# A change to a kernel

A Trainium2 kernel in raw Bass. Each change is traced through the code before it is run; then its result is given, and at the end why.

## The inputs

From the reference program:

~~~python
D_MODEL = 1024
BATCH = 1
SEQ = 256
DEPTH = 2
HEAD_DIM = 64
H_GDN = (3 * D_MODEL) // (8 * HEAD_DIM)
H_MOBA = D_MODEL // (4 * HEAD_DIM)
H_MLSTM = D_MODEL // HEAD_DIM - H_GDN - H_MOBA
W_GDN = H_GDN * HEAD_DIM
W_MOBA = H_MOBA * HEAD_DIM
W_MLSTM = H_MLSTM * HEAD_DIM
MIX_WIDTH = W_GDN + W_MOBA + W_MLSTM
CONV_WIDTH = 4
GDN_CHUNK = 64
MLSTM_CHUNK = 64
MOBA_BLOCK = 256
MOBA_TOPK = 3
MOBA_Q_BLOCK = 128
D_FF = 2816
N_SUB = 3
ALPHA = (2 * DEPTH) ** 0.25
BETA_INIT = (8 * DEPTH) ** -0.25
ADA_INIT = 0.1
LN_EPS = 1e-5
NORM_EPS = 1e-6
IN_SIZES = [3 * W_GDN, H_GDN, H_GDN, W_GDN,
            3 * W_MOBA,
            2 * W_MLSTM, W_MLSTM, H_MLSTM, H_MLSTM, W_MLSTM]
IN_SPLITS = [int(s) for s in np.cumsum(IN_SIZES)[:-1]]
D_IN = int(sum(IN_SIZES))
GRID_W = 64
CTX_LEN = 256
N_MIXERS = 4
Q_BLOCK = 128
ROPE_BASE = 10000.0
EPS = 1e-6
F32 = jnp.float32
MLA_HEADS = 16
MLA_Q_RANK = 384
MLA_KV_RANK = 256
MLA_NOPE = 64
MLA_ROPE = 32
MLA_V = 64
GLA_HEADS = 4
def setup_inputs(seed=0):
    out = dict(first_inputs(seed))
    for name, value in second_inputs(seed + 1).items():
        if name != "x":
            out[name + "_2"] = value
    return out
def setup_inputs(seed=0):
    import zlib
    import numpy as np
    out = dict(_drawn_inputs(seed))
    spreads = {}
    factors = {'ada_b': 3.015,
     'gdn_norm': 8.0,
     'mlstm_i_bias': 8.0,
     'mlstm_norm': 7.971,
     'ada_b_2': 2.808,
     'norm_g_2': 2.798,
     'mla_q_norm_2': 8.0,
     'mla_w_uq_2': 3.043,
     'mla_kv_norm_2': 8.0,
     'gla_b_gf_2': 7.374,
     'gla_b_gb_2': 8.0,
     'gla_o_norm_2': 5.885}
    for name, (base, spread) in spreads.items():
        noise = np.random.default_rng([zlib.crc32(name.encode()), seed]).standard_normal(out[name].shape)
        drawn = base * np.exp(spread * noise) if base else spread * noise
        out[name] = __import__('jax').numpy.asarray(drawn.astype(out[name].dtype))
    for name, factor in factors.items():
        out[name] = (out[name] * factor).astype(out[name].dtype)
    return out
~~~

## The kernel

This version passes the check below. Parts that the changes do not touch are left out, as marked.

~~~python
from contextlib import ExitStack
import numpy as np
import concourse.bass as bass
from concourse import mybir
ALU = mybir.AluOpType
ACT = mybir.ActivationFunctionType
AX = mybir.AxisListType
F32 = mybir.dt.float32
F32R = mybir.dt.float32r
P = 128
T = 256
D = 1024
KT = D // P
DEPTH = 2
FF = 2816
FT = FF // P
ALPHA = (2 * DEPTH) ** 0.25
LN_EPS, EPS = 1e-5, 1e-6
NEG = -1e30
CHUNK = 2048
RING = 5
SPLIT = 3
LEVELS = [1, 2, 4, 8, 16, 32, 64]
HD = 64
QS = HD ** -0.5
MLA_H, MLA_DK = 16, 96
MLA_SCALE = MLA_DK ** -0.5
GLA_H, GLA_SCALE = 4, P ** -0.5
GDN0, GA0, GB0, GZ0 = 0, 1152, 1158, 1164
MOBA0, MLQK0, MLV0, MLI0, MLF0, MLO0 = 1548, 2316, 3084, 3468, 3474, 3480
WIN_TILES = ([GDN0 + P * i for i in range(9)] + [GZ0 + P * i for i in range(3)] + [MOBA0 + P * i for i in range(4)]
             + [MLQK0 + P * i for i in range(6)] + [MLO0 + P * i for i in range(3)])
WIN_ORDER = [12] + list(range(12)) + [13, 14, 15]
ROW_A, ROW_B, ROW_I, ROW_F = 0, 32, 64, 96
COLS = {}
# ... lines 36 to 42 left out
NCOLS = _at
TAB = {}
# ... lines 45 to 49 left out
NTAB = _at
WK = 18944
QKV, MQK, VT, ROWS, COLT, SCR = 0, 3840, 4864, 6144, 7424, 7680
class Steps:
    def __init__(self, semaphore, found):
        self.semaphore, self.found, self.count = semaphore, found, 0
    def named(self, *key):
        self.count += 1
        if key:
            assert key not in self.found, key
            self.found[key] = (self.semaphore.name, self.count)
def build(nc, stream, cols_in, tab_in, wg_in, xt_in, ct_in, out, marks):
    found, order = {}, []
    with ExitStack() as ctx:
        def sb(name, shape, dtype=F32):
            return ctx.enter_context(nc.sbuf_tensor(name, shape, dtype))
        def sem(name):
            return ctx.enter_context(nc.semaphore(name))
# ... lines 68 to 70 left out
        low = nc.alloc_sbuf_tensor_at("low", [P, RING, CHUNK], F32R, offset=ring_at)
        res = sb("res", [P, KT, 2 * T])
        xs = sb("xs", [P, KT, 2, 2 * T], F32R)
        xhi, xlo = xs[:, :, 0, :], xs[:, :, 1, :]
        whi = sb("whi", [P, SPLIT, CHUNK], F32R)
        tab = sb("tab", [P, NTAB])
        cols = sb("cols", [P, NCOLS])
        wk = sb("wk", [P, WK])
        sc = sb("sc", [P, 24])
        mod = sb("mod", [P, 2, 48])
        aux = sb("aux", [P, 2, 32])
        small = sb("small", [P, 48])
        PS = ctx.enter_context(nc.psum_tensor("ps", [P, 8, 512], F32))
        tensor_done, scalar_done = sem("tensor_done"), sem("scalar_done")
        vector_done, gpsimd_done = sem("vector_done"), sem("gpsimd_done")
        signals = {"tensor_done": tensor_done, "scalar_done": scalar_done, "vector_done": vector_done, "gpsimd_done": gpsimd_done}
        params_in = sem("params_in")
        tokens_in = sem("tokens_in")
        gates_in = sem("gates_in")
        out_stored = sem("out_stored")
        landed = [sem(f"chunk_landed_{i}") for i in range(RING)]
        def step(*key):
            return marks[key][1] if marks else 1
        def step_of(*key):
            return (signals[marks[key][0]], marks[key][1]) if marks else (vector_done, 1)
        def bank(b, lo=0, hi=512):
            return PS[:, b, lo:hi]
        def banks(b, n):
            return PS[:, :, :].rearrange("p b n -> p (b n)")[:, b * 512:b * 512 + n]
        def W(at, n):
            return wk[:, at:at + n]
        def table(name, lo=0, n=None):
            a, m = TAB[name]
            return tab[:, a + lo:a + lo + (m - lo if n is None else n)]
        def col(name, i=0, n=1):
            a, _ = COLS[name]
            return cols[:, a + i:a + i + n]
        def tiles(ap, n):
            return ap.rearrange("p (t n) -> p t n", n=n)
        def over(ap, k):
            return ap.unsqueeze(1).to_broadcast([ap.shape[0], k, ap.shape[1]])
        def each(ap, n):
            return ap.unsqueeze(2).to_broadcast([ap.shape[0], ap.shape[1], n])
# ... lines 114 to 117 left out
        XS = slice(T, 2 * T)
        CS = slice(0, T)
# ... lines 120 to 126 left out
        mqk = tiles(W(MQK, 1024), 256)
        zg, og = res[:, 0:3, CS], res[:, 3:6, CS]
        vt = tiles(W(VT, 1280), 640)
        r_cs, r_rw, r_max, r_nm, r_beta = [W(ROWS + 256 * i, 256) for i in range(5)]
# ... lines 131 to 134 left out
        g0 = SCR + 7680
        g_kb = tiles(W(g0, 768), 256)
        g_eg, g_kg, g_qd, g_kd = [tiles(W(g0 + 768 + 384 * i, 384), 128) for i in range(4)]
        g_ekd = g_kd
        g_vb = qkv[:, 6:9]
        g_vbt = tiles(W(g0 + 2304, 768), 384)
        g_kdt = W(g0 + 3072, 384)
        g_vn = tiles(W(QKV + 1536, 768), 384)
        g_r1, g_s = W(g0, 384), W(g0 + 384, 192)
        o_sq, o_rstd, o_tmp = W(SCR, 768), W(SCR + 1536, 768), W(SCR + 3072, 768)
        m_s, m_pt = W(SCR, 2048), W(SCR + 2048, 2048)
# ... lines 146 to 172 left out
        a_ato = [W(512 * d, 512) for d in range(2)]
        a_st = tiles(W(5120, 2048), 256)
        a_qd = [a_b[d][0] for d in range(2)]
        a_e = [W(13312 + 1024 * i, 1024) for i in range(2)]
        a_m = [W(15360 + 1024 * i, 1024) for i in range(2)]
        a_kd, a_kdt = a_e, a_m
        a_o = W(13312, 2048)
        a_rs = tab[:, TAB["neg_t"][0]:TAB["neg_t"][0] + 1024]
        a_sq = W(15360, 2048)
        GATE, SPLIT_MODS = 8, (2, 5)
        def mixer_ada(m):
            return {0: 0, 1: 1, 3: 2, 4: 3, 6: 4, 7: 5, 9: 6, 10: 7} if m in SPLIT_MODS else {i: i for i in range(12)}
        def late_ada(m, p):
            return GATE + p // 2 if m in SPLIT_MODS and p % 2 and p < 8 else None
        def mod_area(m, ch):
            return 12800 if m == 7 else 0 if m not in SPLIT_MODS else g0 if ch < GATE else 4096
        def mod_acc(m, ch):
            n = 512 if m < 6 else 1024
            return tiles(W(mod_area(m, ch) + n * (ch % 2), n), 256)
        def mod_prod(m, ch):
            return W(mod_area(m, ch) + (1024 if m < 6 else 2048), 2048)
        def by_gpsimd(m, ch):
            if m == 0:
                return []
            if m == 7:
                return [1] if ch % 2 else []
            return [1] if m == 6 else [0]
        block = ctx.enter_context(nc.Block())
        @block.tensor
        def _(eng):
            done = Steps(tensor_done, found)
            last = [None]
            splits = [0]
            x = (xhi, xlo)
            def mm(o, l, r, start, stop, free=False):
                last[0] = nc.tensor.matmul(o, l, r, start=start, stop=stop, skip_group_check=free)
            def turn(o, i, k=128):
                last[0] = nc.tensor.transpose(o, i, ident[0:k, 0:k])
            def row_tile(parity):
                if parity:
                    last[0].then_inc(tensor_done, 1)
                    done.named()
                    eng.wait_ge(tensor_done, done.count)
            def take(*tag):
                n, i = len(order), splits[0]
                order.append(tag)
                splits[0] += 1
                found["chunk_no", i] = ("", n)
                found[("split_no",) + tag] = ("", i)
                eng.wait_ge(vector_done, step("split", i))
                return whi[:, i % SPLIT, :], low[:, n % RING, :]
            def release():
                last[0].then_inc(tensor_done, 1)
                done.named("used", splits[0] - 1)
                found["chunk", found["chunk_no", splits[0] - 1][1]] = found["used", splits[0] - 1]
            def both(w, n):
                return [tiles(part, n) for part in w]
            def mm3(o, l, r, at_l, at_r, start, stop, free=False):
                mm(o, l[0][at_l], r[0][at_r], start, False, free)
                mm(o, l[0][at_l], r[1][at_r], False, False, free)
                mm(o, l[1][at_l], r[0][at_r], False, stop, free)
            def take_plain(*tag):
                n = len(order)
                order.append(tag)
                eng.wait_ge(landed[n % RING], 16 * (n // RING + 1))
                return ring[:, n % RING, :]
            def release_plain():
                last[0].then_inc(tensor_done, 1)
                done.named("chunk", len(order) - 1)
            def leave(*tag):
                found[("chunk_no",) + tag] = ("", len(order))
                order.append(tag)
            def mod_cols(m, ch):
                eng.wait_ge(gpsimd_done, step("modsum", m, ch))
                n = 1 if m < 6 else 2
                if ch == 0 and m:
                    eng.wait_ge(vector_done, step("mod", m - 1))
                late = 32 if m in SPLIT_MODS and ch >= GATE else 0
                for t in range(2):
                    for i in range(n):
                        c = (2 * ch + t) * n + i + late
                        mm(bank(7, c, c + 1), mod_acc(m, ch)[:, 2 * i, P * t:P * t + P], ones[:, 0:1], True, True)
                last[0].then_inc(tensor_done, 1)
                done.named("modcol", m, ch)
                if ch == 11:
                    found["modps", m] = found["modcol", m, ch]
            def ffn(l, f):
                m = 3 * l + 2 * f
                eng.wait_ge(vector_done, step("xm", m, 0))
                for p in range(12):
                    if p < FT // 2:
                        for j in (2 * p, 2 * p + 1):
                            w = both(take("w13", l, f, j), 256)
                            b = 4 + j % 3
                            if j >= 3:
                                eng.wait_ge(vector_done, step("h", m, j - 3))
                            for half in range(2):
                                for k in range(KT):
                                    if j == 0 and half == 0 and k == 4:
                                        eng.wait_ge(vector_done, step("xm", m))
                                    mm3(bank(b, 256 * half, 256 * half + 256), w, x, np.s_[:, k, P * half:P * half + P],
                                        np.s_[:, k, XS], k == 0, k == KT - 1)
                            release()
                            found["ab", m, j] = found["used", splits[0] - 1]
                            if j % 2 == 0 and late_ada(m, p):
                                leave("ada", m, late_ada(m, p))
                    if p >= 1:
                        w = both(take("w2", l, f, p - 1), D)
                        for i in range(2):
                            j = 2 * p - 2 + i
                            eng.wait_ge(vector_done, step("h", m, j))
                            for t in range(KT):
                                mm3(bank(t // 2, 256 * (t % 2), 256 * (t % 2) + 256), w, (ff_hhi[j % 4], ff_hlo[j % 4]),
                                    np.s_[:, i, P * t:P * t + P], np.s_[:, :], j == 0 and t % 2 == 0, j == FT - 1, free=True)
                            if i:
                                release()
                                found["down", m, j] = found["down", m, j - 1] = found["used", splits[0] - 1]
                    leave("ada", m + 1, p)
                    if p and late_ada(m, p - 1):
                        mod_cols(m, late_ada(m, p - 1))
                    if p:
                        mod_cols(m + 1, p - 1)
                found["acc", m] = found["down", m, FT - 1]
            def norm_sums(m):
                for t in range(KT):
                    eng.wait_ge(vector_done, step("res", m, t))
                    mm(bank(4, 0, 256), ones, tiles(ff_res, 256)[:, t], t == 0, t == KT - 1)
                last[0].then_inc(tensor_done, 1)
# ... lines 301 to 308 left out
            def mixer(l):
# ... lines 310 to 369 left out
                def head(ap, h, c=None):
                    a = ap[64 * (h % 2):64 * (h % 2) + 64, h // 2, :]
                    return a if c is None else a[:, P * c:P * c + P]
                K, Q = qkv[:, 3:6], qkv[:, 0:3]
# ... lines 374 to 422 left out
                def tt(h, c):
                    return g_tt[:, P * (2 * h + c):P * (2 * h + c) + P]
# ... lines 425 to 435 left out
                S = tiles(g_s, 64)
# ... lines 437 to 532 left out
            def rms(m):
                for t in range(KT):
                    eng.wait_ge(scalar_done, step("sq2", m, t // 4))
                    mm(bank(6), ones, tiles(sq2, 512)[:, t], t == 0, t == KT - 1)
                last[0].then_inc(tensor_done, 1)
                done.named("ms2", m)
# ... lines 539 to 610 left out
                def scores(h):
                    eng.wait_ge(vector_done, step("q_read", h))
                    if h:
                        eng.wait_ge(scalar_done, step("exp2", h - 1))
                    for t in range(2):
                        mm(bank(2, 256 * t, 256 * t + 256), q_h[h % 2][0:96, P * t:P * t + P], k_h[0:96, h % 8, CS], True, True)
                    for t in range(2):
                        mm(bank(3 + t), q_h[h % 2][0:96, T + P * t:T + P * t + P], k_h[0:96, h % 8, :], True, True)
                    last[0].then_inc(tensor_done, 1)
                    done.named("s2", h)
# ... lines 621 to 670 left out
            def gla():
# ... lines 672 to 778 left out
                for ch in range(4):
                    w = both(take("wout2", 1, ch), 256)
                    for t in range(2):
                        n = 2 * ch + t
                        for k in range(KT):
                            mm3(bank(4 + ch, 256 * t, 256 * t + 256), w, x, np.s_[:, k, P * t:P * t + P], np.s_[:, k, XS], k == 0, k == KT - 1)
                    release()
                    found["y2", m, ch] = found["used", splits[0] - 1]
                for t in range(KT):
                    eng.wait_ge(scalar_done, step("fsq"))
                    mm(bank(0, 0, 256), ones, tiles(ff_sq, 256)[:, t], t == 0, t == KT - 1)
                last[0].then_inc(tensor_done, 1)
                done.named("fsum")
            eng.wait_ge(params_in, 32)
            for ch in range(12):
                leave("ada", 0, ch)
                mod_cols(0, ch)
            for l in range(DEPTH):
                ffn(l, 0)
                norm_sums(3 * l)
                mixer(l)
                norm_sums(3 * l + 1)
                ffn(l, 1)
                norm_sums(3 * l + 2)
            mla()
            gla()
        @block.sync
        def _(eng):
            eng.dma_start(cols[:, :], cols_in).then_inc(params_in, 16)
            eng.dma_start(tab[:, :], tab_in).then_inc(params_in, 16)
            eng.dma_start(res[:, :, XS], xt_in.rearrange("(k p) t -> p k t", p=P)).then_inc(tokens_in, 16)
            mid = found["chunk_no", found["split_no", "w13", 1, 1, 4][1]][1]
            wg_after = found["chunk_no", found["split_no", "gla_in", 0][1]][1] if marks else -1
            for n in range(stream.shape[0]):
                if n >= RING:
                    eng.wait_ge(*step_of("chunk", n - RING))
                    if marks and ("chunk_too", n - RING) in marks:
                        eng.wait_ge(*step_of("chunk_too", n - RING))
                eng.dma_start(ring[:, n % RING, :], stream[n]).then_inc(landed[n % RING], 16)
                if n == wg_after:
                    eng.wait_ge(vector_done, step("q_read", MLA_H - 1))
                    eng.dma_start(wg, wg_in).then_inc(gates_in, 16)
                if n == mid:
                    eng.wait_ge(vector_done, step("lh", 4))
                    eng.dma_start(res[:, :, CS], ct_in.rearrange("(k p) t -> p k t", p=P)).then_inc(tokens_in, 16)
            eng.wait_ge(vector_done, step("final"))
            eng.dma_start(out.rearrange("(k p) t -> p k t", p=P), tiles(ff_cen, 256)).then_inc(out_stored, 16)
            eng.wait_ge(out_stored, 16)
        @block.scalar
        def _(eng):
            done = Steps(scalar_done, found)
            def act(o, i, f, *key, **kw):
                done.named(*key)
                return nc.scalar.activation(o, i, f, **kw)
            splits = [0]
            def split_to(i):
                while splits[0] <= i and ("chunk_no", splits[0]) in found:
                    i0 = splits[0]
                    n = found["chunk_no", i0][1]
                    eng.wait_ge(landed[n % RING], 16 * (n // RING + 1))
                    if i0 >= SPLIT:
                        eng.wait_ge(tensor_done, step("used", i0 - SPLIT))
                    act(whi[:, i0 % SPLIT, :], ring[:, n % RING, :], ACT.Copy, "hi", i0).then_inc(scalar_done, 1)
                    splits[0] += 1
            def split_no(*tag):
                return found[("split_no",) + tag][1]
            def rsqrt(ap, *key):
                eng.wait_ge(scalar_done, done.count)
                act(ap, ap, ACT.Ln).then_inc(scalar_done, 1)
                eng.wait_ge(scalar_done, done.count)
                act(ap, ap, ACT.Exp, *key, scale=-0.5).then_inc(scalar_done, 1)
            def affine(m, o, i, scale, bias, kts, *key):
                for t in kts:
                    act(o[:, t], i[:, t], ACT.Identity, *(key if t == kts[-1] else ()),
                        scale=scale[:, t:t + 1], bias=bias[:, t:t + 1]).then_inc(scalar_done, 1)
            def modulate():
                m, x = 0, aux[:, 0, :]
                eng.wait_ge(vector_done, step("aux", m))
                x3 = tiles(xt, 256)
                affine(m, x3, res[:, :, XS], x[:, 0:8], mod[:, 0, 0:8], range(0, 4), "xm_a", m)
                for half in range(2):
                    ts_ = slice(4 * half, 4 * half + 4)
                    eng.wait_ge(scalar_done, done.count)
                    if half:
                        eng.wait_ge(vector_done, step("xm_d", m))
                    act(xhi[:, ts_, XS], x3[:, ts_], ACT.Copy, "xh", m, half).then_inc(scalar_done, 1)
            def norm(m, last):
                split_to(last + 2)
# ... lines 867 to 883 left out
            def ffn(l, f):
                m = 3 * l + 2 * f
                if m == 0:
                    modulate()
                eng.wait_ge(scalar_done, done.count)
                act(tiles(ff_ax, 256), res[:, :, XS], ACT.Copy, "ax", m, scale=ALPHA).then_inc(scalar_done, 1)
                for j in range(FT):
                    split_to(split_no("w13", l, f, j) + 1)
                    eng.wait_ge(tensor_done, step("ab", m, j))
                    if j >= 2:
                        eng.wait_ge(vector_done, step("h", m, j - 2))
                    act(ff_sil[j % 2], bank(4 + j % 3, 0, 256), ACT.Silu, "sil", m, j).then_inc(scalar_done, 1)
                    split_to(split_no("w13", l, f, j) + 2)
                norm(m, split_no("w2", l, f, FT // 2 - 1))
            def mixer(l):
# ... lines 899 to 992 left out
                eng.wait_ge(scalar_done, done.count)
                act(tiles(ff_ax, 256), res[:, :, XS], ACT.Copy, "ax", m, scale=ALPHA).then_inc(scalar_done, 1)
                norm(m, split_no("wout", l, 3))
            def rms(m):
                if m == 6:
                    eng.wait_ge(tokens_in, 32)
                if m == 6:
                    eng.wait_ge(tensor_done, step("acc", 5))
                else:
                    eng.wait_ge(vector_done, step("o_read", 7))
                for half in range(2):
# ... lines 1004 to 1006 left out
                    else:
                        eng.wait_ge(scalar_done, step("normed", 5))
                    act(tiles(sq2, 512)[:, 4 * half:4 * half + 4], res[:, 4 * half:4 * half + 4, :], ACT.Square, "sq2", m, half).then_inc(scalar_done, 1)
                eng.wait_ge(vector_done, step("ms2e", m))
                rsqrt(rs2[:, 0:512], "rs2", m)
# ... lines 1012 to 1021 left out
                eng.wait_ge(vector_done, step("xm_d", m))
                act(xhi[:, :, XS], x3[:, :, XS], ACT.Copy, "xh", m, 1).then_inc(scalar_done, 1)
            def mla():
                m = 6
# ... lines 1026 to 1071 left out
            def pt_copy(h):
                eng.wait_ge(tensor_done, step("pt", h))
                act(pt_h[:, 0:1024], banks(5, 1024), ACT.Copy, "pt_a", h).then_inc(scalar_done, 1)
            def gla():
                m = 7
                rms(m)
                eng.wait_ge(tensor_done, step("y2", 6, 7))
                for n in range(1, 17):
                    split_to(split_no("gla_in", n // 2) + 2)
                    eng.wait_ge(tensor_done, step("in2", m, n))
                    if n < 5:
                        act(a_k[0][:, n - 1], bank(n % 6, 0, 256), ACT.Copy).then_inc(scalar_done, 1)
                        act(a_k[1][:, n - 1], bank(n % 6, 256, 512), ACT.Copy, "in2_read", m, n).then_inc(scalar_done, 1)
                    elif n < 9:
                        act(a_q[:, n - 5], bank(n % 6, 0, 256), ACT.Copy, "in2_read", m, n, scale=GLA_SCALE).then_inc(scalar_done, 1)
                    else:
                        act(a_gate[:, n - 9], bank(n % 6, 0, 256), ACT.Silu, "in2_read", m, n).then_inc(scalar_done, 1)
                for ch in range(4):
                    split_to(split_no("gla_v", ch) + 2)
                split_to(split_no("gla_v", 3) + 2)
                for d in range(2):
                    eng.wait_ge(vector_done, step("gab", d))
                    eng.wait_ge(scalar_done, done.count)
                    act(a_ab, a_ab, ACT.Exp, scale=-1.0).then_inc(scalar_done, 1)
                    eng.wait_ge(scalar_done, done.count)
                    act(a_ab, a_ab, ACT.Ln, "gln", d, bias=1.0).then_inc(scalar_done, 1)
                for d in range(2):
                    eng.wait_ge(vector_done, step("cum", d))
                    eng.wait_ge(vector_done, step("cum", 1))
                    e = 255 if d == 0 else 0
                    for h in range(4):
                        act(tiles(a_kd[d], 256)[:, h], a_b[d][0][:, h], ACT.Exp, *(("ekc", d) if h == 3 else ()),
                            scale=-1.0, bias=a_b[d][0][:, h, e:e + 1]).then_inc(scalar_done, 1)
                    eng.wait_ge(scalar_done, done.count)
                    act(a_qd[d], a_b[d][1], ACT.Exp, "eqd", d).then_inc(scalar_done, 1)
                for d in range(2):
                    eng.wait_ge(tensor_done, step("akdt", d))
                    act(a_kdt[d], banks(4 * d, 1024), ACT.Copy, "akdts", d).then_inc(scalar_done, 1)
                for d in range(2):
                    eng.wait_ge(tensor_done, step("ast", d))
                    eng.wait_ge(tensor_done, step("ast", 1))
                    act(a_st[:, 4 * d:4 * d + 4, :], tiles(banks(2 + 4 * d, 1024), 256), ACT.Copy, "ast_read", d).then_inc(scalar_done, 1)
                n = 0
                for li in range(8):
                    for d in range(2):
                        eng.wait_ge(vector_done, step("dif", n))
                        act(a_e[n % 2], a_e[n % 2], ACT.Exp, "ez", n).then_inc(scalar_done, 1)
                        n += 1
                eng.wait_ge(tensor_done, step("ao"))
                eng.wait_ge(scalar_done, done.count)
                act(a_sq, banks(4, 2048), ACT.Square, "aosq").then_inc(scalar_done, 1)
                eng.wait_ge(vector_done, step("aoe"))
                rsqrt(a_rs, "aor")
                for ch in range(4):
                    split_to(split_no("wout2", 1, ch))
                eng.wait_ge(vector_done, step("fres"))
                eng.wait_ge(scalar_done, done.count)
                act(ff_sq, tiles(ff_res, 256), ACT.Square, "fsq").then_inc(scalar_done, 1)
                eng.wait_ge(vector_done, step("fe"))
                rsqrt(ff_rstd, "frs")
            eng.wait_ge(params_in, 32)
            eng.wait_ge(scalar_done, done.count)
            act(sc[:, 0:8], col("c", 0, 8), ACT.Silu).then_inc(scalar_done, 1)
            eng.wait_ge(scalar_done, done.count)
            act(sc[:, 8:24], col("c2", 0, 16), ACT.Silu, "sc").then_inc(scalar_done, 1)
            eng.wait_ge(tokens_in, 16)
            for l in range(DEPTH):
                ffn(l, 0)
                mixer(l)
                ffn(l, 1)
            mla()
            gla()
        @block.vector
        def _(eng):
            done = Steps(vector_done, found)
            v = nc.vector
            def do(ins, *key):
                done.named(*key)
                return ins
            def tt(o, a, b, op, *key):
                return do(v.tensor_tensor(o, a, b, op), *key)
            def ts(o, a, s1, op0, s2=None, op1=None, *key):
                return do(v.tensor_scalar(o, a, s1, None, op0) if op1 is None else v.tensor_scalar(o, a, s1, s2, op0, op1), *key)
            def stt(o, a, s, b, op0, op1, *key):
                return do(v.scalar_tensor_tensor(out=o, in0=a, scalar=s, in1=b, op0=op0, op1=op1), *key)
            def copy(o, a, *key):
                return do(v.tensor_copy(o, a), *key)
            splits = [0]
            def split_to(i):
                while splits[0] <= i and ("chunk_no", splits[0]) in found:
                    i0 = splits[0]
                    n = found["chunk_no", i0][1]
                    eng.wait_ge(scalar_done, step("hi", i0))
                    tt(low[:, n % RING, :], ring[:, n % RING, :], whi[:, i0 % SPLIT, :].bitcast(F32), SUB, "split", i0).then_inc(vector_done, 1)
                    splits[0] += 1
            def split_no(*tag):
                return found[("split_no",) + tag][1]
            def parts(hi, lo, whole, *key):
                eng.wait_ge(vector_done, done.count)
                copy(hi, whole).then_inc(vector_done, 1)
                eng.wait_ge(vector_done, done.count)
                tt(lo, whole, hi.bitcast(F32), SUB, *key).then_inc(vector_done, 1)
            MUL, ADD, SUB = ALU.mult, ALU.add, ALU.subtract
            def mod_part(m, ch):
                vecs = [i for i in range(1 if m < 6 else 2) if i not in by_gpsimd(m, ch)]
                if not vecs:
                    return
                n = found["chunk_no", "ada", m, ch][1]
                w = tiles(ring[:, n % RING, :], 256)
                acc = mod_acc(m, ch)
                if m == 0 and ch == 0:
                    eng.wait_ge(scalar_done, step("sc"))
                if ch >= 2:
                    eng.wait_ge(tensor_done, step("modcol", m, ch - 2))
                eng.wait_ge(landed[n % RING], 16 * (n // RING + 1))
                for k in range(KT):
                    for i in vecs:
                        c = sc[:, k:k + 1] if m < 6 else sc[:, 8 + 2 * k + i:9 + 2 * k + i]
                        a = acc[:, 2 * i + k % 2, :]
                        if k < 2:
                            ts(a, w[:, k, :], c, MUL).then_inc(vector_done, 1)
                        else:
                            eng.wait_ge(vector_done, done.count + 1 - 2 * len(vecs))
                            stt(a, w[:, k, :], c, a, MUL, ADD, *(("modacc", m, ch) if k == KT - 1 and i == vecs[-1] else ())).then_inc(vector_done, 1)
                found[("chunk_too" if by_gpsimd(m, ch) else "chunk", n)] = found["modacc", m, ch]
            def gate(m):
                eng.wait_ge(tensor_done, step("modps", m))
                eng.wait_ge(tensor_done, step("modcol", m + 1, 10))
                eng.wait_ge(vector_done, done.count)
                tt(mod[:, m % 2, 16:24], bank(7, 48, 56), col("ada_b", 24 * m + 16, 8), ADD, "gate", m).then_inc(vector_done, 1)
                eng.wait_ge(vector_done, done.count)
                ts(aux[:, m % 2, 8:16], mod[:, m % 2, 16:24], 1.0, ADD, 0.5, MUL).then_inc(vector_done, 1)
            def modulation(m):
                if m in SPLIT_MODS:
                    eng.wait_ge(tensor_done, step("modcol", m, GATE - 1))
                else:
                    eng.wait_ge(tensor_done, step("modps", m))
                if m >= 2:
                    eng.wait_ge(scalar_done, step("xm_a", m - 2))
                o = mod[:, m % 2, :]
                x = aux[:, m % 2, :]
                if m in SPLIT_MODS:
                    eng.wait_ge(vector_done, done.count)
                    tt(o[:, 0:16], bank(7, 0, 16), col("ada_b", 24 * m, 16), ADD, "mod", m).then_inc(vector_done, 1)
                    eng.wait_ge(vector_done, done.count)
                    ts(x[:, 0:8], o[:, 8:16], 1.0, ADD, None, None, "aux", m).then_inc(vector_done, 1)
                elif m < 6:
                    eng.wait_ge(vector_done, done.count)
                    tt(o[:, 0:24], bank(7, 0, 24), col("ada_b", 24 * m, 24), ADD, "mod", m).then_inc(vector_done, 1)
                    eng.wait_ge(vector_done, done.count)
                    ts(x[:, 0:8], o[:, 8:16], 1.0, ADD).then_inc(vector_done, 1)
                    if m % 3 == 1:
                        eng.wait_ge(vector_done, done.count)
                        ts(x[:, 8:16], o[:, 16:24], 1.0, ADD, None, None, "aux", m).then_inc(vector_done, 1)
                    else:
                        eng.wait_ge(vector_done, done.count)
                        ts(x[:, 8:16], o[:, 16:24], 1.0, ADD, 0.5, MUL, "aux", m).then_inc(vector_done, 1)
                else:
                    eng.wait_ge(vector_done, done.count)
                    tt(tiles(o, 2), tiles(bank(7, 0, 48), 2), each(col("ada_b2", 24 * (m - 6), 24), 2), ADD, "mod", m).then_inc(vector_done, 1)
                    eng.wait_ge(vector_done, done.count)
                    ts(x[:, 0:16], o[:, 16:32], 1.0, ADD).then_inc(vector_done, 1)
                    eng.wait_ge(vector_done, done.count)
                    tt(tiles(x[:, 0:16], 2), tiles(x[:, 0:16], 2), each(col("norm_g", 8 * (m - 6), 8), 2), MUL, "aux", m).then_inc(vector_done, 1)
            def affine(o, i, scale, bias, kts, *key):
                eng.wait_ge(vector_done, done.count)
                for t in kts:
                    ts(o[:, t], i[:, t], scale[:, t:t + 1], MUL, bias[:, t:t + 1], ADD, *(key if t == kts[-1] else ())).then_inc(vector_done, 1)
            def modulate():
                m, x = 0, aux[:, 0, :]
                x3 = tiles(xt, 256)
                affine(x3, res[:, :, XS], x[:, 0:8], mod[:, 0, 0:8], range(4, 8), "xm_d", m)
                for half in range(2):
                    low_part(m, half)
            def low_part(m, half):
                ts_ = slice(4 * half, 4 * half + 4)
                eng.wait_ge(scalar_done, step("xh", m, half))
                eng.wait_ge(vector_done, done.count)
                tt(xlo[:, ts_, XS], tiles(xt, 256)[:, ts_], xhi[:, ts_, XS].bitcast(F32), SUB, *(("xm", m) if half else ("xm", m, 0))).then_inc(vector_done, 1)
            def norm(m, last):
                g = aux[:, m % 2, 8:16]
# ... lines 1253 to 1258 left out
                for t in range(KT):
                    stt(tiles(ff_res, 256)[:, t], bank(t // 2, 256 * (t % 2), 256 * (t % 2) + 256), g[:, t:t + 1],
                        tiles(ff_ax, 256)[:, t], MUL, ADD, "res", m, t).then_inc(vector_done, 1)
                eng.wait_ge(tensor_done, step("mu", m))
                eng.wait_ge(vector_done, done.count)
# ... lines 1264 to 1296 left out
            def ffn(l, f):
                m = 3 * l + 2 * f
                if m == 0:
                    modulate()
                for j in range(FT):
                    split_to(split_no("w13", l, f, j) + 1)
                    eng.wait_ge(tensor_done, step("ab", m, j))
                    eng.wait_ge(scalar_done, step("sil", m, j))
                    tt(ff_prod[j % 2], ff_sil[j % 2], bank(4 + j % 3, 256, 512), MUL).then_inc(vector_done, 1)
                    if j >= 4:
                        eng.wait_ge(tensor_done, step("down", m, j - 4))
                    parts(ff_hhi[j % 4], ff_hlo[j % 4], ff_prod[j % 2], "h", m, j)
                    if j % 2:
                        mod_part(m + 1, j // 2)
                mod_part(m + 1, 11)
                norm(m, split_no("w2", l, f, FT // 2 - 1))
            def mixer(l):
# ... lines 1314 to 1332 left out
                        def cw(tap):
                            return col("gconv", 36 * l + 9 * tap + t) if t < 9 else col("mconv", 24 * l + 6 * tap + t - 16)
# ... lines 1335 to 1367 left out
                I = slice(ROW_I, ROW_I + 32)
# ... lines 1369 to 1376 left out
                B = slice(ROW_B, ROW_B + 32)
# ... lines 1378 to 1509 left out
            def rms(m):
                if m == 6:
                    eng.wait_ge(tokens_in, 32)
                eng.wait_ge(tensor_done, step("ms2", m))
                eng.wait_ge(vector_done, done.count)
# ... lines 1515 to 1521 left out
                x3 = tiles(xt2, 512)
                tt(x3, res[:, :, :], over(rs2[:, 0:512], KT), MUL, "xn2", m).then_inc(vector_done, 1)
                x = tiles(aux[:, m % 2, 0:32], 2)
                md = tiles(mod[:, m % 2, :], 2)
                eng.wait_ge(vector_done, done.count)
                for t in range(KT):
                    ts(x3[:, t, XS], x3[:, t, XS], x[:, t, 0:1], MUL, md[:, t, 0:1], ADD, *(("xm_d", m) if t == 7 else ())).then_inc(vector_done, 1)
                for half, cs in ((0, CS), (1, XS)):
                    eng.wait_ge(scalar_done, step("xh", m, half))
# ... lines 1531 to 1558 left out
                def q_part(h):
                    eng.wait_ge(tensor_done, step("q2", h))
                    if h > 1:
                        eng.wait_ge(tensor_done, step("s2", h - 2))
                    q = q_h[h % 2]
                    eng.wait_ge(vector_done, done.count)
                    tt(q[0:96, :], PS[0:96, 0, :], rope[0:96, :], MUL).then_inc(vector_done, 1)
                    tt(q_rot[64:96, :], PS[96:128, 0, :], rope[96:128, :], MUL).then_inc(vector_done, 1)
                    eng.wait_ge(vector_done, done.count)
                    tt(q[64:96, :], q[64:96, :], q_rot[64:96, :], ADD, "q_read", h).then_inc(vector_done, 1)
                def maxima(h):
                    eng.wait_ge(tensor_done, step("s2", h))
                    if h > 1:
                        eng.wait_ge(scalar_done, step("exp2", h - 2))
                    nm = nmx[:, 4 * (h % 2):4 * (h % 2) + 4]
                    do(v.tensor_reduce(nm[:, 0:2], tiles(bank(2), 256), AX.X, ALU.max, negate=True)).then_inc(vector_done, 1)
                    do(v.tensor_reduce(nm[:, 2:4], tiles(banks(3, 1024), 512), AX.X, ALU.max, negate=True)).then_inc(vector_done, 1)
                    eng.wait_ge(vector_done, done.count)
                    ts(nm, nm, MLA_SCALE, MUL, None, None, "nmx", h).then_inc(vector_done, 1)
                def reciprocals(h):
                    eng.wait_ge(scalar_done, step("exp2", h))
                    sm = rsm[:, 4 * (h % 2):4 * (h % 2) + 4]
                    do(v.reciprocal(sm, sm), "rec", h).then_inc(vector_done, 1)
                def out_part(h):
                    eng.wait_ge(tensor_done, step("o2", h))
                    t = h // 2
                    tt(o_prod, bank(1), gate2[:, t, :], MUL, "o_read", t).then_inc(vector_done, 1)
                    parts(xhi[:, t, :], xlo[:, t, :], o_prod, "o_parts", t)
# ... lines 1587 to 1615 left out
            def pt_copy(h):
                eng.wait_ge(tensor_done, step("pt", h))
                copy(pt_h[:, 1024:1536], bank(7), "pt_d", h).then_inc(vector_done, 1)
            def gla():
# ... lines 1620 to 1634 left out
                for d in range(2):
# ... lines 1636 to 1648 left out
                    for h in range(4):
                        for s in range(2):
                            src = a_u[:, 512 * h + 256 * s:512 * h + 256 * s + 256]
                            do(v.tensor_tensor_scan(a_b[d][s][:, h], ones1, src, 0.0, MUL, ADD),
                               *(("cum", 0) if h == 3 and s == 1 and d == 0 else ())).then_inc(vector_done, 1)
                    if d == 1:
                        eng.wait_ge(vector_done, done.count)
# ... lines 1656 to 1695 left out
                def weigh(n, t):
                    e, kk, qq, lo, hi = t
                    eng.wait_ge(scalar_done, step("ez", n))
                    tt(e[:, :, lo], e[:, :, lo], kk[:, :, lo], MUL).then_inc(vector_done, 1)
                    tt(e[:, :, hi], e[:, :, hi], qq[:, :, hi], MUL, "z", n).then_inc(vector_done, 1)
# ... lines 1701 to 1730 left out
                for h in range(4):
                    for dvh in range(2):
                        stt(o4[:, h, dvh], o4[:, h, dvh], col("o_norm", dvh), g4[:, h, dvh], MUL, MUL).then_inc(vector_done, 1)
                parts(xhi[:, :, XS], xlo[:, :, XS], tiles(a_o, 256), "aod")
                for ch in range(4):
                    split_to(split_no("wout2", 1, ch) + 1)
                    eng.wait_ge(tensor_done, step("y2", m, ch))
                    for t in (2 * ch, 2 * ch + 1):
                        eng.wait_ge(vector_done, done.count)
                        stt(tiles(ff_res, 256)[:, t], bank(4 + ch, 256 * (t % 2), 256 * (t % 2) + 256), mod[:, 1, 32 + 2 * t:33 + 2 * t],
                            res[:, t, XS], MUL, ADD, *(("fres",) if t == 7 else ())).then_inc(vector_done, 1)
                eng.wait_ge(tensor_done, step("fsum"))
                eng.wait_ge(vector_done, done.count)
                ts(ff_rstd, bank(0, 0, 256), 1.0 / D, MUL, EPS, ADD, "fe").then_inc(vector_done, 1)
                eng.wait_ge(scalar_done, step("frs"))
                eng.wait_ge(vector_done, done.count)
                for t in range(KT):
                    stt(tiles(ff_cen, 256)[:, t], tiles(ff_res, 256)[:, t], col("final_g", t), ff_rstd, MUL, MUL,
                        *(("final",) if t == 7 else ())).then_inc(vector_done, 1)
            eng.wait_ge(params_in, 32)
            for ch in range(12):
                mod_part(0, ch)
            modulation(0)
            eng.wait_ge(tokens_in, 16)
            for l in range(DEPTH):
                ffn(l, 0)
                mixer(l)
                ffn(l, 1)
            mla()
            gla()
        @block.gpsimd
        def _(eng):
            done = Steps(gpsimd_done, found)
            def norm_half(m):
                eng.wait_ge(scalar_done, step("rstd", m))
                cen = tiles(ff_cen, 256)[:, 4:8]
                nc.gpsimd.tensor_tensor(cen, cen, over(ff_rstd, 4), ALU.mult).then_inc(gpsimd_done, 1)
                done.named("xn", m, 1)
            def mod_chunk(m, ch):
                acc = mod_acc(m, ch)
                mine = by_gpsimd(m, ch)
                vecs = [i for i in range(1 if m < 6 else 2) if i not in mine]
                if ch == 0 and m:
                    eng.wait_ge(vector_done, step("xm", m - 1))
                if m in SPLIT_MODS and ch == GATE:
                    eng.wait_ge(vector_done, step("xm", m))
                if ch >= 2:
                    eng.wait_ge(tensor_done, step("modcol", m, ch - 2))
                for i in mine:
                    n = found["chunk_no", "ada", m, ch][1]
                    c = sc[:, 0:8] if m < 6 else tiles(sc[:, 8:24], 2)[:, :, i]
                    prod = mod_prod(m, ch)
                    eng.wait_ge(landed[n % RING], 16 * (n // RING + 1))
                    if done.count:
                        eng.wait_ge(gpsimd_done, done.count)
                    nc.gpsimd.tensor_tensor(tiles(prod, 256), tiles(ring[:, n % RING, :], 256), each(c, 256), ALU.mult).then_inc(gpsimd_done, 1)
                    done.named("chunk", n)
                    for half in (1024, 512):
                        eng.wait_ge(gpsimd_done, done.count)
# ... lines 1790 to 1800 left out
            for m in range(8):
                for ch in range(GATE if m in SPLIT_MODS else 12):
                    if m and late_ada(m - 1, ch):
                        mod_chunk(m - 1, late_ada(m - 1, ch))
                    mod_chunk(m, ch)
# ... lines 1806 to 1825 left out
    def put(name, a):
        at, n = TAB[name]
        t[:, at:at + n] = a.reshape(P, n)
# ... lines 1829 to 1852 left out
def parameter_columns(a):
    c = np.zeros((P, NCOLS), np.float32)
    def put(name, x, lo=0):
        at, _ = COLS[name]
        x = np.asarray(x)
        c[:x.shape[0], at + lo:at + lo + x.shape[1]] = x
    def by_tile(v):
        return np.asarray(v).reshape(-1, P).T
# ... lines 1861 to 1869 left out
    for l in range(DEPTH):
# ... lines 1871 to 1874 left out
        c[:, COLS["gdn_norm"][0] + l] = np.tile(a["gdn_norm"][l], 2)
# ... lines 1876 to 1885 left out
def columns(w, starts, kt):
    w = w.reshape(kt, P, -1)
    parts = [np.transpose(w[:, :, s:s + n], (1, 0, 2)) if s >= 0 else np.zeros((P, kt, n), np.float32) for s, n in starts]
    return np.concatenate(parts, 2)
# ... lines 1890 to 1892 left out
        m, ch = tag[1:]
# ... lines 1894 to 1902 left out
        l, ch = tag[1:]
# ... lines 1904 to 1941 left out
def kernel(**inputs):
# ... lines 1943 to 1945 left out
    def program(n_chunks, marks):
        nc = bacc.Bacc("TRN2", target_bir_lowering=False, num_devices=1)
        shapes = {"stream": (n_chunks, P, CHUNK), "cols": (P, NCOLS), "tab": (P, NTAB), "wg": (48, 512), "xt": (D, T), "ct": (D, T)}
        ins = [nc.dram_tensor(f"in_{k}_dram", s, F32, kind="ExternalInput").ap() for k, s in shapes.items()]
        out = nc.dram_tensor("out_0_dram", (D, T), F32, kind="ExternalOutput").ap()
        return nc, build(nc, *ins, out, marks)
    _, (marks, order) = program(1, None)
# ... lines 1953 to 1965 left out
~~~

## The check

Each version is built for the chip and then run in the instruction-level simulator with its race detector on. The run must end, and the outputs must be finite and agree with the reference within bounds. A version can fail by a data race, a semaphore race, a deadlock, NaN or inf, wrong values, a read of memory that it has not written, or a refusal by the build. The simulator fills memory that was never written with NaN and refuses most reads of bytes that still belong to an earlier tile.

## Change 1, to the kernel above

~~~diff
--- before.py
+++ after.py
@@ -84,7 +84,7 @@
         tensor_done, scalar_done = sem("tensor_done"), sem("scalar_done")
         vector_done, gpsimd_done = sem("vector_done"), sem("gpsimd_done")
         signals = {"tensor_done": tensor_done, "scalar_done": scalar_done, "vector_done": vector_done, "gpsimd_done": gpsimd_done}
-        params_in = sem("params_in")
+        cols_in_done, tables_in = sem("cols_in_done"), sem("tables_in")
         tokens_in = sem("tokens_in")
         gates_in = sem("gates_in")
         out_stored = sem("out_stored")
@@ -179,13 +179,13 @@
         a_o = W(13312, 2048)
         a_rs = tab[:, TAB["neg_t"][0]:TAB["neg_t"][0] + 1024]
         a_sq = W(15360, 2048)
-        GATE, SPLIT_MODS = 8, (2, 5)
+        GATE, SPLIT_MODS = 8, (0, 2, 5)
         def mixer_ada(m):
             return {0: 0, 1: 1, 3: 2, 4: 3, 6: 4, 7: 5, 9: 6, 10: 7} if m in SPLIT_MODS else {i: i for i in range(12)}
         def late_ada(m, p):
             return GATE + p // 2 if m in SPLIT_MODS and p % 2 and p < 8 else None
         def mod_area(m, ch):
-            return 12800 if m == 7 else 0 if m not in SPLIT_MODS else g0 if ch < GATE else 4096
+            return 12800 if m == 7 else 0 if m not in SPLIT_MODS or m + ch < GATE else g0 if ch < GATE else 4096
         def mod_acc(m, ch):
             n = 512 if m < 6 else 1024
             return tiles(W(mod_area(m, ch) + n * (ch % 2), n), 256)
@@ -193,7 +193,7 @@
             return W(mod_area(m, ch) + (1024 if m < 6 else 2048), 2048)
         def by_gpsimd(m, ch):
             if m == 0:
-                return []
+                return [] if ch < GATE else [0]
             if m == 7:
                 return [1] if ch % 2 else []
             return [1] if m == 6 else [0]
@@ -256,6 +256,16 @@
                 done.named("modcol", m, ch)
                 if ch == 11:
                     found["modps", m] = found["modcol", m, ch]
+            def first_mod(ch):
+                w = tiles(take_plain("ada", 0, ch), 256)
+                if ch == 1:
+                    eng.wait_ge(scalar_done, step("sc"))
+                for t in range(2):
+                    c = 2 * ch + t
+                    for k in range(KT):
+                        mm(bank(7, c, c + 1), w[:, k, P * t:P * t + P], sc[:, k:k + 1], k == 0, k == KT - 1)
+                release_plain()
+                found["modcol", 0, ch] = found["chunk", len(order) - 1]
             def ffn(l, f):
                 m = 3 * l + 2 * f
                 eng.wait_ge(vector_done, step("xm", m, 0))
@@ -789,9 +799,11 @@
                     mm(bank(0, 0, 256), ones, tiles(ff_sq, 256)[:, t], t == 0, t == KT - 1)
                 last[0].then_inc(tensor_done, 1)
                 done.named("fsum")
-            eng.wait_ge(params_in, 32)
-            for ch in range(12):
+            for ch in range(0, GATE, 2):
                 leave("ada", 0, ch)
+                first_mod(ch + 1)
+                if ch == 0:
+                    eng.wait_ge(tables_in, 16)
                 mod_cols(0, ch)
             for l in range(DEPTH):
                 ffn(l, 0)
@@ -804,9 +816,7 @@
             gla()
         @block.sync
         def _(eng):
-            eng.dma_start(cols[:, :], cols_in).then_inc(params_in, 16)
-            eng.dma_start(tab[:, :], tab_in).then_inc(params_in, 16)
-            eng.dma_start(res[:, :, XS], xt_in.rearrange("(k p) t -> p k t", p=P)).then_inc(tokens_in, 16)
+            eng.dma_start(cols[:, :], cols_in).then_inc(cols_in_done, 16)
             mid = found["chunk_no", found["split_no", "w13", 1, 1, 4][1]][1]
             wg_after = found["chunk_no", found["split_no", "gla_in", 0][1]][1] if marks else -1
             for n in range(stream.shape[0]):
@@ -815,6 +825,10 @@
                     if marks and ("chunk_too", n - RING) in marks:
                         eng.wait_ge(*step_of("chunk_too", n - RING))
                 eng.dma_start(ring[:, n % RING, :], stream[n]).then_inc(landed[n % RING], 16)
+                if n == 1:
+                    eng.dma_start(tab[:, :], tab_in).then_inc(tables_in, 16)
+                if n == 4:
+                    eng.dma_start(res[:, :, XS], xt_in.rearrange("(k p) t -> p k t", p=P)).then_inc(tokens_in, 16)
                 if n == wg_after:
                     eng.wait_ge(vector_done, step("q_read", MLA_H - 1))
                     eng.dma_start(wg, wg_in).then_inc(gates_in, 16)
@@ -1129,12 +1143,12 @@
                 act(ff_sq, tiles(ff_res, 256), ACT.Square, "fsq").then_inc(scalar_done, 1)
                 eng.wait_ge(vector_done, step("fe"))
                 rsqrt(ff_rstd, "frs")
-            eng.wait_ge(params_in, 32)
-            eng.wait_ge(scalar_done, done.count)
+            eng.wait_ge(cols_in_done, 16)
             act(sc[:, 0:8], col("c", 0, 8), ACT.Silu).then_inc(scalar_done, 1)
             eng.wait_ge(scalar_done, done.count)
             act(sc[:, 8:24], col("c2", 0, 16), ACT.Silu, "sc").then_inc(scalar_done, 1)
             eng.wait_ge(tokens_in, 16)
+            eng.wait_ge(tables_in, 16)
             for l in range(DEPTH):
                 ffn(l, 0)
                 mixer(l)
@@ -1747,11 +1761,12 @@
                 for t in range(KT):
                     stt(tiles(ff_cen, 256)[:, t], tiles(ff_res, 256)[:, t], col("final_g", t), ff_rstd, MUL, MUL,
                         *(("final",) if t == 7 else ())).then_inc(vector_done, 1)
-            eng.wait_ge(params_in, 32)
-            for ch in range(12):
+            eng.wait_ge(cols_in_done, 16)
+            for ch in range(0, GATE, 2):
                 mod_part(0, ch)
             modulation(0)
             eng.wait_ge(tokens_in, 16)
+            eng.wait_ge(tables_in, 16)
             for l in range(DEPTH):
                 ffn(l, 0)
                 mixer(l)
@@ -1770,6 +1785,8 @@
                 acc = mod_acc(m, ch)
                 mine = by_gpsimd(m, ch)
                 vecs = [i for i in range(1 if m < 6 else 2) if i not in mine]
+                if m == 0 and ch < GATE and ch % 2:
+                    return
                 if ch == 0 and m:
                     eng.wait_ge(vector_done, step("xm", m - 1))
                 if m in SPLIT_MODS and ch == GATE:
~~~

### Trace

1. Diff in order.
   - `params_in` becomes `cols_in_done` and `tables_in`.
   - `SPLIT_MODS` gains 0.
   - `mod_area` gains `or m + ch < GATE`.
   - `by_gpsimd(0, ch)` gives `[0]` from ch 8.
   - New `first_mod(ch)` on TensorE writes bank 7 from ring chunks.
   - The TensorE prologue alternates `leave` + `first_mod(ch + 1)` + `mod_cols(0, ch)` for ch 0, 2, 4, 6, with one `tables_in` wait.
   - Sync loads `tab` after stream chunk 1 and `res[:, :, XS]` after chunk 4.
   - Scalar waits for `cols_in_done`, then `tables_in` after `tokens_in`, and loses a wait on its own count.
   - Vector runs `mod_part` for even ch below 8 only, with the same two new waits.
   - `mod_chunk` on GpSimd returns for m 0, odd ch below 8.

2. Parameter semaphores. One DMA raises `cols_in_done` to 16, and one raises `tables_in` to 16. Scalar reads `col("c")` and `col("c2")` after 16. The removed `eng.wait_ge(scalar_done, done.count)` had count 0, since `act` had not run. Vector needs `sc`, held by `step("sc")` at ch 0, and `ada_b` in `cols`. `ones` is first used in `mod_cols(0, 0)`, which follows the `tables_in` wait; `first_mod(1)`, before that wait, reads only `w` and `sc`. Whether `ones` lies in `tab` is in an omitted line, but that order covers it. These loads are ordered.

3. Can the later loads deadlock? `tab` is issued after n = 1 and `res` after n = 4, and RING is 5, so no chunk wait (n >= 5) comes before either. No cycle.

4. `first_mod` operands. `w[:, k, P*t:P*t+P]` is 128 x 128 and `sc[:, k:k+1]` is 128 x 1, both in SBUF, and the output is a column of bank 7. The groups close one at a time: k 0 starts and k 7 stops, 8 matmuls per column. The PSUM page says a starting matmul clears bits over the bank, not data, so finished columns keep their values. For ch 1, 3, 5, 7 the columns are 2-3, 6-7, 10-11, 14-15. `take_plain` waits for `landed`, and `sc` is waited for at ch 1. `release_plain` names `("chunk", len(order)-1)` and modcol takes the same count. Legal and complete.

5. Even chunks. `mod_acc(0, ch)` for ch 0, 2, 4, 6 always picks slot `n * 0` = W(0, 512). Is slot 0 overwritten while TensorE reads it? `mod_part` waits for `modcol(0, ch-2)` when ch >= 2, so ch 2 waits for modcol 0, and ch 6 for modcol 4. GpSimd has the same wait in `mod_chunk`. Its summing lines are partly left out. The reuse itself is guarded.

6. Who guards the read of bank 7 by `modulation(0)`? With 0 in `SPLIT_MODS` the line is `eng.wait_ge(tensor_done, step("modcol", m, GATE - 1))`, i.e. modcol(0, 7). The TensorE order in the prologue is:
   - ch 0: first_mod(1), mod_cols(0, 0), counts 1, 2
   - ch 2: first_mod(3), mod_cols(0, 2), counts 3, 4
   - ch 4: first_mod(5), mod_cols(0, 4), counts 5, 6
   - ch 6: first_mod(7), mod_cols(0, 6), counts 7, 8

   modcol(0, 7) is therefore 7, while columns 12 and 13 of bank 7 are written by the matmuls whose increment gives 8.

7. Does another wait cover count 8? Before `modulation(0)` the last vector waits are in `mod_part(0, 6)`: modcol(0, 4) = 6, landed, and its own modacc steps. `m >= 2` is false. Then come `eng.wait_ge(vector_done, done.count)` and `tt(o[:, 0:16], bank(7, 0, 16), ...)`. Nothing in that chain requires count 8. Meanwhile `mod_cols(0, 6)` waits for `gpsimd_done` step modsum(0, 6), which has to follow the vector's last accumulation, so TensorE cannot write columns 12-13 until about when the vector engine is already free to read. Two engines then touch bank 7, columns 12-13, one writing and one reading, with nothing ordering them. The PSUM page calls simultaneous TensorE-write and VectorE-read of one bank and quadrant a collision. If chunk 7 was handled early, the read also comes before the write and finds columns not yet written. This is a fault on the printed lines.

8. The late chunks of m 0. `late_ada(0, p)` for p 1, 3, 5, 7 gives 8, 9, 10, 11. TensorE leaves them at j = 2p and sums them at p + 1. GpSimd does them in the m 1 loop at ch 1, 3, 5, 7. Chunk 8 waits for xm(0) and modcol(0, 6). The columns are `2*ch + t + 32` = 48..55, which is what `gate` reads. The area is 4096, apart from m 1's area 0. No circular wait appears.

9. `mod_area` for other m. The condition carries m in a sum. For m 2, ch 0 gives 2 < 8, so the area is 0; ch 5 gives 7, still 0; ch 6 gives g0 = 15360. For m 5, ch 0, 1, 2 go to 0. Before the change all of these were at g0. Is W(0, ...) free in the mixer? `QKV` is 0 and `MQK` 3840; `g_vn = tiles(W(QKV + 1536, 768), 384)`, and the mixer reads `K, Q = qkv[:, 3:6], qkv[:, 0:3]`. The definition of `qkv` is in an omitted line, but the QKV offset points to 0..3839.

10. For m 2 GpSimd writes products at W(1024, 2048) and accumulators at W(0, 1024), 0 to 3071 in all. Its waits are xm(1), modcol(2, ch-2), landed and its own count. None concerns the mixer's projection results, which `mixer_ada` places among these chunks. The mixer's writers are left out, so the exact instruction cannot be quoted. An unordered overlap is likely, and an ordered one would leave wrong q, k, v.

11. Weighing. The fault in step 7 is met first, in the prologue, and holds on every schedule as an unordered pair: the vector waits for 7 while columns 12-13 need 8. A reading of unwritten PSUM is its possible side effect, depending on when chunk 7 is handled. The step 10 overlap comes later and points the same way. The forecast is a data race on PSUM bank 7 between `mod_cols(0, 6)` and the first `tt` of `modulation(0)`.

Verdict before the run: it fails with a data race (chance of passing: 3 in 100).

### Result

The version read memory that it had not written, or went out of bounds.

~~~text
RuntimeError: Attempt to read data for psum tensor ps (id: 1) accessed memory that's partially uninitialized
~~~

## Trying a fix

Step 7 found it: `ps` is partially uninitialized where `tt(o[:, 0:16], bank(7, 0, 16), ...)` reads columns 12 and 13 after count 7 alone. The wait must require `modcol(0, 6)`, count 8. Step 10's area slip is mended too: only m 0's early chunks take area 0.

~~~diff
--- before.py
+++ after.py
@@ -186,5 +186,5 @@
             return GATE + p // 2 if m in SPLIT_MODS and p % 2 and p < 8 else None
         def mod_area(m, ch):
-            return 12800 if m == 7 else 0 if m not in SPLIT_MODS or m + ch < GATE else g0 if ch < GATE else 4096
+            return 12800 if m == 7 else 0 if m not in SPLIT_MODS or (m == 0 and ch < GATE) else g0 if ch < GATE else 4096
         def mod_acc(m, ch):
             n = 512 if m < 6 else 1024
@@ -1218,5 +1218,5 @@
             def modulation(m):
                 if m in SPLIT_MODS:
-                    eng.wait_ge(tensor_done, step("modcol", m, GATE - 1))
+                    eng.wait_ge(tensor_done, step("modcol", m, GATE - 1 if m else GATE - 2))
                 else:
                     eng.wait_ge(tensor_done, step("modps", m))
~~~

Count 8 comes after all eight prologue groups, so all sixteen columns are written before the read, and no cycle arises because `modsum(0, 6)` needs only earlier vector work. Modulations 2 and 5 return to the areas of the passing version. What remains is the late gate of m 0, whose call in `norm` is left out and likely follows `SPLIT_MODS`; its area matches what m 2 and m 5 already use. Passing is likely. Chance of passing: 86 in 100.

The patched version passed the check.

The run confirms the two edits together, not on a chip; neither was tested alone. The wait is a cure and gives up no needed overlap. The area edit rests on left-out mixer lines. "only m 0's early chunks take area 0" holds only within `SPLIT_MODS`: `0 if m not in SPLIT_MODS` gives it to m 1, 3, 4 and 6 too. "needs only earlier vector work" is false: GpSimd's `if ch >= 2` also waits for modcol(0, 4).

## Why change 1 failed

A counting wait covers increments up to its value, and the highest chunk index need not be the step issued last; the rule comes from the code's own counts. Before the change m 0 was outside `SPLIT_MODS`, so `modulation(0)` waited for `step("modps", m)`, the last of twelve chunks in rising order.

A chip would be harmed too (not run): Vector could take leftover PSUM contents as scale values, and by the Trainium skill's PSUM page a TensorE write that overlaps a VectorE read of one bank and quadrant is a collision error.

The trace in hindsight. Steps 6 and 7 found the pair, with correct counts; step 11 chose the wrong kind. It ranked the unwritten read as a "possible side effect" and assumed that the unordered pair would be reported as a race. Step 7 left the timing at "If chunk 7 was handled early" and did not follow it.

The printed waits make it the likelier order: `mod_part(0, 6)` begins after modcol(0, 4) and then runs eight passes over 256 elements, while TensorE needs only the landed chunk and 16 one-column matmuls to finish chunk 7. After that the missing write still needs a GpSimd step, while the read needs none.

Steps 9 and 10 are right that `m + ch < GATE` also moved chunks of m 2 and m 5 to offset 0. The patched version tests `m == 0 and ch < GATE` instead. No run shows what that overlap would have done.

To carry over. When a change reorders the steps that write what a reader takes, recount which of those steps is issued last and check that the reader's wait covers it, whatever its index. Later writes to other columns of the bank do not supply the reader's values. If it does not, compare what the reader and the missing writer each still need, to tell a read of unwritten PSUM from a reported race.
